# A change to a kernel

A Trainium2 kernel in raw Bass. Each change is traced through the code before it is run; then its result is given, and at the end why.

## The inputs

From the reference program:

~~~python
D_MODEL = 1024
BATCH = 1
SEQ = 512
DEPTH = 2
DEC_BATCH = 8
DEC_SEQ = 1
PAST_LEN = 1024
PAGE_SIZE = 128
DN_HEADS = 4
DN_DK = 128
DN_DV = 128
DN_CONV = 4
DN_CHUNK = 64
DA_HEADS = 4
DA_DH = 64
DA_DV = 2 * DA_DH
FFN_DIM = ((8 * D_MODEL // 3 + 127) // 128) * 128
PLE_DIM = 256
Q_BLOCK = 128
RMS_EPS = 1e-6
DN_QK = DN_HEADS * DN_DK
DN_V = DN_HEADS * DN_DV
DN_CONV_CH = 2 * DN_QK + DN_V
DA_QK = DA_HEADS * 2 * DA_DH
DA_V = DA_HEADS * DA_DV
IN_WIDTHS = (DN_CONV_CH, DN_V, DN_HEADS, DN_HEADS, DA_QK, DA_QK, DA_V, D_MODEL, D_MODEL)
D_IN = DN_CONV_CH + DN_V + 2 * DN_HEADS + 2 * DA_QK + DA_V + 2 * D_MODEL
kernel_name = "hybrid_deltanet_diffattn_macaron_step"
~~~

The reference program's inputs, by name, type and shape:

~~~text
x_prompt: float32 [1, 512, 1024]
x_sample: float32 [8, 1, 1024]
cache_k: float32 [2, 80, 128, 4, 128]
cache_v: float32 [2, 80, 128, 4, 128]
state_delta: float32 [2, 8, 4, 128, 128]
state_conv: float32 [2, 8, 3, 1536]
page_table: int32 [8, 8]
p_prompt: float32 [2, 1, 512, 256]
p_sample: float32 [2, 8, 1, 256]
norm_ffn1: float32 [2, 1024]
ffn1_w1: float32 [2, 1024, 2816]
ffn1_w3: float32 [2, 1024, 2816]
ffn1_w2: float32 [2, 2816, 1024]
norm_mix: float32 [2, 1024]
w_in: float32 [2, 1024, 5640]
dn_conv_w: float32 [2, 4, 1536]
dn_a_log: float32 [2, 4]
dn_dt_bias: float32 [2, 4]
dn_norm: float32 [2, 128]
da_lambda_q1: float32 [2, 64]
da_lambda_k1: float32 [2, 64]
da_lambda_q2: float32 [2, 64]
da_lambda_k2: float32 [2, 64]
da_norm: float32 [2, 128]
w_a: float32 [2, 512, 1024]
w_b: float32 [2, 512, 1024]
w_o: float32 [2, 1024, 1024]
norm_ffn2: float32 [2, 1024]
ffn2_w1: float32 [2, 1024, 2816]
ffn2_w3: float32 [2, 1024, 2816]
ffn2_w2: float32 [2, 2816, 1024]
norm_ple: float32 [2, 1024]
w_ple_gate: float32 [2, 1024, 1024]
w_ple: float32 [2, 256, 1024]
norm_final: float32 [1024]
~~~

## The kernel

This version passes the check below. Parts that the changes do not touch are left out, as marked.

~~~python
import math
from contextlib import ExitStack
import numpy as np
import concourse.bass as bass
from concourse import mybir
ALU = mybir.AluOpType
ACT = mybir.ActivationFunctionType
AXX = mybir.AxisListType.X
F32 = mybir.dt.float32
R32 = mybir.dt.float32r
I32 = mybir.dt.int32
P = 128
# ... lines 13 to 106 left out
        self.sem, self.steps, self.iters, self.bias, self.count = sem, steps, iters, bias, 0
    def at(self, step, layer, i=0):
        n = len(self.steps)
        return layer * (self.iters * n) + i * n + (self.bias + self.steps.index(step) + 1)
# ... lines 111 to 117 left out
def hybrid_trunk(nc, A, O):
    ctx = ExitStack()
    with ctx:
        base = [(nc.sbuf_base + 31) // 32 * 32]
        def at(name, shape, dt, offset):
            return nc.alloc_sbuf_tensor_at(name, shape, dt, offset=offset)
# ... lines 124 to 220 left out
        S, Sd, vn = hr.sb("S", [P, 2, H, P]), hr.sb("Sd", [P, H, P]), hr.sb("vn", [P, 2, 2 * P])
# ... lines 222 to 252 left out
        ps = ctx.enter_context(nc.psum_tensor("ps", [P, 8, 512], F32))
# ... lines 254 to 257 left out
            return ctx.enter_context(nc.semaphore(name))
        NE = 102
        NH = 32
        FREE = 2
        raw_ready = [sem("raw_ready0"), sem("raw_ready1")]
        hi_done = sem("hi_done")
        split_done = sem("split_done")
        block_done = sem("block_done")
        half_done = sem("half_done")
        half_evac = sem("half_evac")
        evac = sem("evac")
        hh_ready = sem("hh_ready")
        h_ready = sem("h_ready")
        h_free = sem("h_free")
        ple_half, pg_ready, sg_ready, x_ready6 = (sem(n) for n in ("ple_half", "pg_ready", "sg_ready", "x_ready6"))
        sq_ready = sem("sq_ready")
        acc_ready = sem("acc_ready")
        sum_ready = sem("sum_ready")
        rt_ready = sem("rt_ready")
        a_done = sem("a_done")
        hl_done, hg_done = sem("hl_done"), sem("hg_done")
        ta_ready, silu_done = sem("ta_ready"), sem("silu_done")
        g_ready, gh_done, gl_done = sem("g_ready"), sem("gh_done"), sem("gl_done")
        outs = sem("outs")
        passed = {n: sem(f"passed_{n}") for n in ("sp", "pe", "dve", "act", "pool")}
        NORMS = 4
        def stand(eng, name):
            eng.sem_inc(passed[name], 1)
        def pair(b):
            return ps[:, b:b + 2, 0:HT]
        def halves(t):
            return t.rearrange("p (a c) -> p a c", a=2)
        def track(name, steps, iters=1, bias=0):
            return Track(sem(name), steps.split(), iters, bias)
        levels = range(1, LV)
        PAGES_HELD = [s * NPAGE + h * 4 + g for h in range(2) for s in range(NSEQ) if h or s > 3 for g in range(4)]
        VALUES = (1, 1, 1, 2, 1, 0, 1, 2, 1, 0, 1, 2, 0, 0, 0, 1, 1, 1)
        loads, late_loads, par_load = sem("loads"), sem("late_loads"), sem("par_load")
        first_hi, first_lo = sem("first_hi"), sem("first_lo")
        x_load = [sem(f"x_load{n}") for n in range(4)]
        start_dve, start_act = sem("start_dve"), sem("start_act")
        y_ready = sem("y_ready")
        half_product, half_evac2, half_gate, half_x, half_sq, half_sum, half_root = (
            sem(n) for n in ("half_product", "half_evac2", "half_gate", "half_x", "half_sq", "half_sum", "half_root"))
        cv_ready = sem("cv_ready")
        cv_done = sem("cv_done")
        cm_load, ba_load, sc_load = sem("cm_load"), sem("ba_load"), sem("sc_load")
        tail_out, s_out, kv_out = (sem(n) for n in ("tail_out", "s_out", "kv_out"))
        st_out = [sem("st_out0"), sem("st_out1")]
        st_load, p_load = [sem("st_load0"), sem("st_load1")], sem("p_load")
        k_load = [sem(f"k_load{n}") for n in range(4)]
        t_pe = track("t_pe", "ba tok gcum sab")
        t_dve = track("t_dve", "csam ba bt ax g kdx sexp sab")
        t_act = track("t_act", "csam w beta softplus decays asam")
        l_act = track("l_act", "sq0 sq1 rt0 rt1", 4)
        l_pe = track("l_pe", "sum0 sum1", 4)
        l_dve = track("l_dve", "n0 n1", 4)
        def per(steps, *of):
            return " ".join(f"{n}{g}" for g in of for n in steps.split())
        lv = " ".join(f"w{l}0 w{l}1 t{l}0 u{l}0 t{l}1 u{l}1" for l in levels[:-1])
        d_pe = track("d_pe", "e0 qk0 x00 x01 kt0 vt0 kt1 vt1 e1 qk1 x10 kt2 vt2 x11 kt3 vt3 u00 t00 u01 t01 "
                     + lv + " w50 w51 u50 u51 kc0 kc1 vn0 ds0 " + " ".join(f"vn{n}" + (f" o{n // 2 - 1}" if n % 2 == 0 else "") + f" ds{n}" for n in range(1, 8)) + " o3")
        d_dve = track("d_dve", "z0 lb0 at0 nt0 qd00 z1 qd01 ke0 kd0 ke1 kd1 lb1 at1 nt1 qd10 qd11 ke2 kd2 ke3 kd3 t00 t01 "
                      + " ".join(f"t{l}0 t{l}1" for l in levels[:-1]) + " kc0 kc1 " + " ".join(f"vn{n} s{n} sd{n}" for n in range(7)) + " vn7 s7")
        d_act = track("d_act", "l0 x00 x01 vt0 vt1 l1 x10 x11 vt2 vt3 u00 u01 "
                      + " ".join(f"w{l}0 w{l}1 u{l}0 u{l}1" for l in levels) + " o0 o1 o2 o3")
        d_pool = track("d_pool", " ".join(f"m{l}0 m{l}1" for l in range(LV)))
        s_pe = track("s_pe", " ".join(f"q{b} r{b} t{b} o{b}0 o{b}1 o{b}2 o{b}3" for b in range(2)))
        s_dve = track("s_dve", "cols " + " ".join(f"z{b} q{b} u{b} x{b} m{b} o{b}0 o{b}1 o{b}2 o{b}3" for b in range(2)))
        s_pool = track("s_pool", "a0 a1")
        q_pe = track("q_pe", "k0 k1 own " + " ".join(f"k{j}" for j in range(2, 16)) + " p " + " ".join(f"v{j}" for j in range(16)) + " so")
        q_dve = track("q_dve", "qz own k0 max c pz o")
        q_act = track("q_act", "exp os")
        q_pool = track("q_pool", "qz pz")
        NI = 4 * H
        def item(i):
# ... lines 334 to 342 stand in the diff
        n_pe = track("n_pe", " ".join(f"sum{k}" for k in range(8)))
        n_dve = track("n_dve", " ".join(f"y{k} yl{k}" for k in range(8)))
        g_act = track("g_act", " ".join(f"s{n}" for n in range(8)) + " h0 h1 h2 h3")
        g_dve = track("g_dve", "m0 l0 m1 l1 m2 l2 m3 l3")
        p_act = track("p_act", "hi")
        p_dve = track("p_dve", "lo")
        e_act = track("e_act", "s", 4)
        e_dve = track("e_dve", "x", 4)
        block = ctx.enter_context(nc.Block())
        def page_index(sp_, n):
            return sp_.value_load(pages[0:1, n:n + 1], min_val=0, max_val=A["cache_v"].shape[1] - 1)
        def cache_pages(sp_, cache, L, t, known):
            s, half = (t % NSEQ, t // NSEQ) if t < 16 else ((t - 16) // 2, t % 2)
            for g in range(4):
                n = s * NPAGE + half * 4 + g
                pg = known[n] if n in known else page_index(sp_, n)
                sp_.dma_start(kb[t % 4][:, g, :], cache[L, bass.ds(pg, 1)].rearrange("o p c -> p (o c)")
                              ).then_inc(k_load[t % 4], 16)
        def cache_ready(eng, L, t):
            eng.wait_ge(k_load[t % 4], (L * 8 + t // 4 + 1) * 64)
        @block.sync
        def _(sp_):
            def load(L, n, p, src, cols=2048):
                sp_.wait_ge(split_done, L * NB + (n + 1))
                half = cols // 2
                for a0 in (0, half):
                    sp_.dma_start(raw[:, p, a0:a0 + half], src[:, a0:a0 + half]).then_inc(raw_ready[p], 16)
            def dyn(w, L, i):
                return w[L, bass.ds(i, 1)].rearrange("o p c -> p (o c)")
            def ffn(L, nb, up, down, first=0):
                with sp_.Fori(first, KF // 2) as i:
                    for p in range(2):
                        load(L, nb + 2 * i + p, p, dyn(up, L, 2 * i + p))
                with sp_.Fori(0, KD) as i:
                    for hf in range(2):
                        load(L, nb + KF + 2 * i + hf, hf, dyn(down, L, 2 * i + hf), cols=11 * P)
            def seq(L, n0, n1):
                for n in range(n0, n1):
                    load(L, n, n % 2, A["w_in"][L, n - B_IN])
            def state_load(L, b):
                sp_.dma_start(st[b][:, :, :], A["state_delta"][L, 4 * b:4 * b + 4].rearrange("s h k v -> k s h v")
                              ).then_inc(st_load[b], 16)
            def state_store(L, b):
                sp_.wait_ge(s_dve.sem, s_dve.at(f"o{b}3", L))
                sp_.dma_start(O["delta_sample"][L, 4 * b:4 * b + 4].rearrange("s h k v -> k s h v"), st[b][:, :, :]
                              ).then_inc(st_out[b], 16)
            def x_in(n):
                sp_.dma_start(X[:, 2 * n:2 * n + 2, :], A["x"][:, 2 * n:2 * n + 2, :]).then_inc(x_load[n], 16)
            load(0, 0, 0, A["ffn1_up"][0, 0])
            sp_.dma_start(par[:, :], A["par"][:, 0:G_LAM]).then_inc(par_load, 16)
            x_in(0)
            for n in range(1, 4):
                x_in(n)
            sp_.dma_start(CC[:, :], A["const_core"]).then_inc(loads, 16)
            load(0, 1, 1, A["ffn1_up"][0, 1])
            sp_.dma_start(lrow[:, :], A["par"][:, G_LAM:NG]).then_inc(late_loads, 16)
            sp_.dma_start(pages[:, :], A["page_table"].rearrange("(o s) g -> o (s g)", o=1)).then_inc(late_loads, 16)
            for L in range(DEPTH):
                ffn(L, 0, A["ffn1_up"], A["ffn1_down"], first=1)
                seq(L, B_IN, B_IN + 2)
                sp_.wait_ge(evac, L * NE + (FREE + 30))
                sp_.dma_start(CM[:, :], A["const_mix"]).then_inc(cm_load, 16)
                sp_.dma_start(scin[:, :, :], A["state_conv"][L]).then_inc(sc_load, 16)
                sp_.dma_start(wba[:, :, :], A["w_ba"][L]).then_inc(ba_load, 16)
                seq(L, B_IN + 2, B_IN + 10)
                sp_.wait_ge(t_dve.sem, t_dve.at("csam", L))
                sp_.wait_ge(sc_load, L * 16 + 16)
                sp_.dma_start(O["conv_tail"][L], rawtail[:, :, :]).then_inc(tail_out, 16)
                sp_.dma_start(O["conv_old"][L], scin[:, :, 8:24]).then_inc(tail_out, 16)
                if L == 0:
                    sp_.wait_ge(late_loads, 32)
                known = {}
                for n in range(4):
                    seq(L, B_IN + 10 + n, B_IN + 11 + n)
                    known.update((m, page_index(sp_, m)) for m in PAGES_HELD[n * len(PAGES_HELD) // 4:(n + 1) * len(PAGES_HELD) // 4])
                sp_.wait_ge(evac, L * NE + 42 + FREE)
# ... lines 419 to 442 left out
                sp_.wait_ge(d_dve.sem, d_dve.at("s7", L))
# ... lines 444 to 446 left out
                sp_.wait_ge(a_pe.sem, a_pe.at("at33", L))
                load(L, B_GATE + 1, 1, A["w_gate"][L, 1])
                sp_.wait_ge(a_pe.sem, a_pe.at("out3", L))
# ... lines 450 to 500 left out
        def _(pe):
# ... lines 502 to 593 left out
            for L in range(DEPTH):
# ... lines 595 to 624 left out
                nc.tensor.matmul(ps[0:NSEQ, 6, 64:72], BA[:, SEQ:T], CC[:, C_FOLD:C_FOLD + 2 * H], start=True, stop=True
                                 ).then_inc(t_pe.on("tok", L), 1)
# ... lines 627 to 647 left out
                def decay(G):
                    pe.wait_ge(d_dve.sem, d_dve.at(f"z{G}", L))
# ... lines 650 to 654 left out
                def grams(G):
                    if G:
                        pe.wait_ge(d_dve.sem, d_dve.at("nt0", L))
# ... lines 658 to 674 left out
                def tokens(p):
# ... lines 676 to 678 left out
                    else:
                        pe.wait_ge(d_dve.sem, d_dve.at(f"kd{p - 2}", L))
                        pe.wait_ge(d_act.sem, d_act.at(f"vt{p - 2}", L))
                    for v in range(2):
# ... lines 683 to 686 left out
                        last.then_inc(d_pe.on(f"vt{p}" if v else f"kt{p}", L), 1)
# ... lines 688 to 694 left out
                def invert_first(G):
                    pe.wait_ge(d_pool.sem, d_pool.at(f"m0{G}", L))
                    if G:
                        pe.wait_ge(d_dve.sem, d_dve.at("kd3", L))
                        pe.wait_ge(d_act.sem, d_act.at("vt2", L))
                    else:
                        pe.wait_ge(d_act.sem, d_act.at("x11", L))
                        pe.wait_ge(d_dve.sem, d_dve.at("nt1", L))
# ... lines 703 to 706 left out
                def invert_low(l, G):
                    pe.wait_ge(d_pool.sem, d_pool.at(f"m{l}{G}", L))
                    pe.wait_ge(d_dve.sem, d_dve.at(f"t{l - 1}{G}", L))
# ... lines 710 to 759 left out
                def key(t):
# ... lines 761 to 764 left out
                    elif s == 0:
                        pe.wait_ge(q_dve.sem, q_dve.at("qz", L))
                        pe.wait_ge(d_dve.sem, d_dve.at("nt1", L))
# ... lines 768 to 772 left out
                def probs():
                    pe.wait_ge(q_dve.sem, q_dve.at("c", L))
                    pe.wait_ge(d_dve.sem, d_dve.at("kc0", L))
# ... lines 776 to 778 left out
                def value(j):
                    s, half = j // 2, j % 2
                    cache_ready(pe, L, 16 + j)
                    if j == 0:
                        pe.wait_ge(q_dve.sem, q_dve.at("pz", L))
                        pe.wait_ge(s_dve.sem, s_dve.at("o13", L))
                    for g in range(4):
                        last = nc.tensor.matmul(ps[32 * g:32 * g + 32, 3, :], Pz[:, 4 * half + g, 32 * s:32 * s + 32], kb[j % 4][:, g, :],
                                                start=j == 0, stop=j == 15)
                    last.then_inc(q_pe.on(f"v{j}", L), 1)
                def sample_out():
                    pe.wait_ge(q_act.sem, q_act.at("os", L))
                    for h in range(H):
                        last = nc.tensor.matmul(ps[:, 3, h * NSEQ:(h + 1) * NSEQ], Osb[:, h * P:(h + 1) * P],
                                                CM[:, M_SEL + h * NSEQ:M_SEL + (h + 1) * NSEQ], start=True, stop=True)
                    last.then_inc(q_pe.on("so", L), 1)
                def att_tok(h):
                    if h:
                        pe.wait_ge(a_act.sem, a_act.at(f"at{h - 1}3", L))
                    else:
                        pe.wait_ge(q_dve.sem, q_dve.at("max", L))
                    for t in range(4):
                        last = tr(ps[:, 6, t * P:(t + 1) * P], U[:, U_V + h, t * P:(t + 1) * P])
                    last.then_inc(a_pe.on(f"vt{h}", L), 1)
                def att_scores(h, q):
                    n = (q + 1) * P
                    if h or q:
                        pe.wait_ge(a_dve.sem, a_dve.at(f"max{h}{q - 1}" if q else f"max{h - 1}3", L))
                    else:
                        pe.wait_ge(d_dve.sem, d_dve.at("kc0", L))
                    for m in range(2):
                        r = slice(HD * m, HD * (m + 1))
                        last = nc.tensor.matmul(ps[:, 4 + m, 0:n], U[r, U_Q + h, q * P:(q + 1) * P], U[r, U_K + h, 0:n],
                                                start=True, stop=True)
                    last.then_inc(a_pe.on(f"score{h}{q}", L), 1)
                def att_tr(h, q):
                    pe.wait_ge(a_dve.sem, a_dve.at(f"attn{h}{q}", L))
                    pe.wait_ge(a_act.sem, a_act.at(f"at{h}{q - 1}" if q else f"vt{h}", L))
                    for t in range(q + 1):
                        last = tr(ps[:, 6, t * P:(t + 1) * P], sc[:, q % 2, 0, t * P:(t + 1) * P])
                    last.then_inc(a_pe.on(f"at{h}{q}", L), 1)
                def att_out(h):
                    pe.wait_ge(a_act.sem, a_act.at(f"at{h}3", L))
                    if h:
                        pe.wait_ge(a_act.sem, a_act.at(f"out{h - 1}", L))
                    else:
                        pe.wait_ge(q_dve.sem, q_dve.at("pz", L))
                    for t in range(4):
                        last = nc.tensor.matmul(ps[:, 7, t * P:SEQ], vtok[:, h % 2, t * P:(t + 1) * P], aT[:, t, t * P:SEQ],
                                                start=t == 0, stop=t == 3)
                    last.then_inc(a_pe.on(f"out{h}", L), 1)
                def scan_new(n):
                    G, x = n // 4, n % 4
                    if n:
                        pe.wait_ge(d_dve.sem, d_dve.at(f"s{n - 1}", L))
                    else:
                        pe.wait_ge(d_dve.sem, d_dve.at("kc1", L))
                        pe.wait_ge(d_act.sem, d_act.at("u51", L))
                    for a in range(2):
                        for h in (2 * a, 2 * a + 1):
                            b = part(h % 2)
                            last = nc.tensor.matmul(ps[b, 0, wide(0, h)], Ui[b, G, cell(x, h)], Vt[b, n // 2, wide(n % 2, h)],
                                                    start=True, stop=n == 0)
                        if n:
                            for h in (2 * a, 2 * a + 1):
                                last = nc.tensor.matmul(ps[part(h % 2), 0, wide(0, h)], U[:, 4 + h, CH * n:CH * (n + 1)],
                                                        S[:, n % 2, turn(h), :], start=False, stop=True)
                    last.then_inc(d_pe.on(f"vn{n}", L), 1)
                def scan_state(n):
                    pe.wait_ge(d_dve.sem, d_dve.at(f"vn{n}", L))
                    if n % 2 == 0 and n:
                        pe.wait_ge(d_act.sem, d_act.at(f"o{n // 2 - 1}", L))
                    for h in range(H):
                        b = part(h % 2)
                        last = nc.tensor.matmul(ps[:, 1 + h % 2, wide(0, h)], Kd[b, n // 2, wide(n % 2, h)], vn[b, n % 2, wide(0, h)],
                                                start=True, stop=True)
                    last.then_inc(d_pe.on(f"ds{n}", L), 1)
                def scan_out(n):
                    G, x, y = n // 4, n % 4, n % 2
                    def out(h):
                        return ps[:, 1 + h % 2, 256 + h // 2 * P + CH * y:256 + h // 2 * P + CH * (y + 1)]
                    for a in range(2):
                        if n:
                            for h in (2 * a, 2 * a + 1):
                                nc.tensor.matmul(out(h), S[:, n % 2, turn(h), :], U[:, h, CH * n:CH * (n + 1)], start=True, stop=False)
                        for h in (2 * a, 2 * a + 1):
                            b = part(h % 2)
                            last = nc.tensor.matmul(out(h), vn[b, n % 2, wide(0, h)], attnT[b, G, cell(x, h)], start=n == 0, stop=True)
                    if y:
                        last.then_inc(d_pe.on(f"o{n // 2}", L), 1)
                decay(0)
                grams(0)
                expand(0, 0)
                block_low(L, 51, 43, 7)
                expand(0, 1)
                tokens(0)
                tokens(1)
                decay(1)
                grams(1)
                expand(1, 0)
                tokens(2)
                expand(1, 1)
                tokens(3)
                key(0)
                invert_first(0)
                key(1)
                own_score()
                state_read(0)
                key(2)
                invert_first(1)
                state_back(0)
                key(3)
                for l in levels:
                    invert_low(l, 0)
                    if l < LV - 1:
                        key(3 * l + 1)
                    else:
                        state_outer(1, 1)
                    if l == 2:
                        state_outer(0, 2)
                    elif l == 3:
                        state_read(1)
                    invert_low(l, 1)
                    if l == 1:
                        state_turn(0)
                    elif l == 4:
                        state_turn(1)
                    if l < LV - 1:
                        key(3 * l + 2)
                    if l == 1:
                        state_outer(0, 0)
                    invert(l, 0)
                    if l == 1:
                        state_outer(0, 1)
                    elif l == 2:
                        state_outer(0, 3)
                    elif l == 3:
                        state_back(1)
                    elif l == 4:
                        state_outer(1, 0)
                    else:
                        state_outer(1, 2)
                    if l < LV - 1:
                        key(3 * l + 3)
                    invert(l, 1)
                kcd(0)
                kcd(1)
                att_tok(0)
# ... lines 927 to 932 stand in the diff
                        att_tr(*divmod(i - 2, 4))
                    if i < NI:
                        if i % 2:
                            scan_state(i // 2)
                        else:
                            scan_new(i // 2)
                    if i > 1 and i % 2 == 0 and i <= NI:
                        scan_out(i // 2 - 1)
# ... lines 941 to 947 stand in the diff
                sample_out()
                pe.wait_ge(d_dve.sem, d_dve.at("s7", L))
                pe.wait_ge(d_act.sem, d_act.at("o3", L))
                def head_sum(k):
                    pe.wait_ge(n_act.sem, n_act.at(f"sq{k}", L))
                    if k > 1:
                        pe.wait_ge(n_act.sem, n_act.at(f"rt{k - 2}", L))
                    else:
                        pe.wait_ge(a_act.sem, a_act.at("out3", L))
                    for c in range(2):
                        last = nc.tensor.matmul(ps[:, 4 + 2 * (k % 2) + c, 0:HT], ones, tb[:, k % 2, c * HT:(c + 1) * HT],
                                                start=True, stop=True)
                    last.then_inc(n_pe.on(f"sum{k}", L), 1)
                def gate_mid(j):
                    head_sum(j)
                    if j == 0:
                        pe.wait_ge(q_dve.sem, q_dve.at("o", L))
                for j in range(8):
                    block_low(L, B_GATE + j, 44 + j, 8 + j, mid=lambda: gate_mid(j))
                pe.wait_ge(n_dve.sem, n_dve.at("yl3", L))
                pe.wait_ge(evac, L * NE + (52 + FREE))
                for t, (i, j) in enumerate(AB):
                    n = B_GATE + 8 + i
                    if j == 0:
                        split_ready(L, n)
                    elif i == 0:
                        pe.wait_ge(n_dve.sem, n_dve.at("yl7", L))
                    banks_ready(L, 52 + t)
                    product(n % 2, 256, 4, 2, Yh, Yl, 4 * (t % 2), k0=4 * j, at=1024 * j, done=block_done if j else a_done)
                for i in range(4):
                    block8(L, B_O + i, 60 + i, i % 2, None, rh=Mh, rl=Ml,
                           before=(lambda k: pe.wait_ge(g_dve.sem, g_dve.at(f"l{k // 2}", L))) if i == 0 else None)
                ffn(L, B_UP2, 64, 2, 1)
                pe.wait_ge(p_dve.sem, p_dve.at("lo", L))
                stand(pe, "pe")
                for i in range(4):
                    if i % 2 == 0:
                        split_ready(L, B_PLE + i // 2)
                    banks_ready(L, 94 + i)
                    product(i // 2, 512, 2, 2, PTh, PTl, 4 * (i % 2), at=256 * (i % 2), done=block_done if i % 2 else a_done)
                def ple_sum(k):
                    if k == 5:
                        banks_ready(L, 99)
                        norm_sum(L, 3)
                for i in range(4):
                    split_ready(L, B_PLE + 2 + i)
                    banks_ready(L, 98 + i)
                    if i == 1:
                        pe.wait_ge(rt_ready, L * NORMS + 4)
                    if i < 3:
                        product(i % 2, 256, KD, 2, Hh, Hl, 4 * (i % 2), before=None if i else ple_sum)
                    else:
                        product(1, 256, KD, 1, Hh, Hl, 4, done=ple_half)
                        if L + 1 < DEPTH:
                            product(1, 256, KD, 1, Hh, Hl, 6, at=P, each=h_free)
            for c in range(2):
                for k in range(KD):
                    o = k * 256 + P
                    h, l = whi[:, 1, o:o + P], wlo[:, 1, o:o + P]
                    for n, (w, x) in enumerate(((h, Hh), (h, Hl), (l, Hh))):
                        last = nc.tensor.matmul(ps[:, 6 + c, 0:HT], w, x[:, k, c * HT:(c + 1) * HT],
                                                start=k == 0 and n == 0, stop=k == KD - 1 and n == 2)
                last.then_inc(half_product, 1)
            for c in range(2):
                pe.wait_ge(half_evac2, c + 1)
                pe.wait_ge(acc_ready, DEPTH * NH - 1)
                nc.tensor.matmul(ps[:, 6 + c, 0:HT], ones, acc[:, c * HT:(c + 1) * HT], start=True, stop=False)
                pe.wait_ge(half_sq, c + 1)
                nc.tensor.matmul(ps[:, 6 + c, 0:HT], ones, ta[:, 1, c * HT:(c + 1) * HT], start=False, stop=True
                                 ).then_inc(half_sum, 1)
        def split_chunk_act(act, L, nj, m, par, ready):
            ready()
            act.wait_ge(h_ready, L * NH + KD * nj + m + 1)
            nc.scalar.activation(ta[:, par, :], Xc(m), ACT.Square).then_inc(sq_ready, 1)
            nc.scalar.activation(col(Hh, m), Xc(m), ACT.Copy, scale=gain(L, nj, m)).then_inc(hh_ready, 1)
        def split_chunk_dve(dve, L, nj, m, par):
# ... lines 1024 to 1038 left out
        def _(act):
# ... lines 1040 to 1095 left out
            for L in range(DEPTH):
# ... lines 1097 to 1152 left out
                def decay(G):
                    act.wait_ge(d_pe.sem, d_pe.at(f"e{G}", L))
                    if G:
                        act.wait_ge(d_dve.sem, d_dve.at("nt0", L))
# ... lines 1157 to 1159 left out
                def expand(G, b):
                    act.wait_ge(d_pe.sem, d_pe.at(f"x{G}{b}", L))
                    if G or b:
                        act.wait_ge(d_dve.sem, d_dve.at("qd00" if b and not G else f"qd{G}0" if b else "qd01", L))
                    A_(Eb[:, :], ps[:, 7, :], ACT.Exp).then_inc(d_act.on(f"x{G}{b}", L), 1)
                def values(p):
                    act.wait_ge(d_pe.sem, d_pe.at(f"vt{p}", L))
                    A_(Vt[:, p, :], ps[:, 1 + 2 * (p % 2), :], ACT.Copy).then_inc(d_act.on(f"vt{p}", L), 1)
# ... lines 1168 to 1176 left out
                def att_tok(h):
                    act.wait_ge(a_pe.sem, a_pe.at(f"vt{h}", L))
                    if h > 1:
                        act.wait_ge(a_pe.sem, a_pe.at(f"out{h - 2}", L))
                    A_(vtok[:, h % 2, :], ps[:, 6, :], ACT.Copy).then_inc(a_act.on(f"vt{h}", L), 1)
                def att_exp(h, q):
                    n = (q + 1) * P
                    act.wait_ge(a_dve.sem, a_dve.at(f"max{h}{q}", L))
# ... lines 1185 to 1188 left out
                def att_tr(h, q):
                    act.wait_ge(a_pe.sem, a_pe.at(f"at{h}{q}", L))
                    A_(aT[:, 0:q + 1, q * P:(q + 1) * P], ps[:, 6, 0:(q + 1) * P].rearrange("p (t c) -> p t c", c=P), ACT.Copy
                       ).then_inc(a_act.on(f"at{h}{q}", L), 1)
                def att_out(h):
                    act.wait_ge(a_pe.sem, a_pe.at(f"out{h}", L))
# ... lines 1195 to 1225 left out
                for i in range(NI + 2):
                    if i >= 6 and i % 4 == 2:
                        att_out((i - 6) // 4)
                    if i > 1:
                        att_tr(*divmod(i - 2, 4))
                    if i > 1 and i % 4 == 0:
                        scan_out(i // 4 - 1)
                    if i < NI:
                        if i > 1 and i % 4 == 1:
                            att_tok(i // 4)
                        att_exp(*divmod(i, 4))
                        if i in (9, 11, 13):
                            normal((i - 9) // 2)
                    elif i == NI:
# ... lines 1240 to 1338 left out
        def _(pool):
# ... lines 1340 to 1355 left out
            for L in range(DEPTH):
# ... lines 1357 to 1361 left out
                def mask(l, G):
# ... lines 1363 to 1365 left out
                    else:
                        pool.wait_ge(d_dve.sem, d_dve.at(f"nt{G}", L))
# ... lines 1368 to 1389 left out
                for h in range(H):
                    if h > 1:
                        pool.wait_ge(a_dve.sem, a_dve.at(f"max{h - 2}3", L))
                    elif h == 0:
                        pool.wait_ge(d_dve.sem, d_dve.at("kc1", L))
# ... lines 1395 to 1398 left out
        def _(dve):
# ... lines 1400 to 1476 left out
            for L in range(DEPTH):
# ... lines 1478 to 1539 left out
                dve.wait_ge(t_pe.sem, t_pe.at("tok", L))
# ... lines 1541 to 1578 left out
                def spread(G):
# ... lines 1580 to 1582 left out
                    TT(z, inner(g), rows(M_UPC), ALU.mult).then_inc(d_dve.on(f"z{G}", L), 1)
                def decays(G):
# ... lines 1585 to 1587 left out
                    TT(flat(Lb[:, :]), flat(Lx[:, :]), inner(negb[:, 2 * G:2 * G + 2, :]), ALU.mult).then_inc(d_dve.on(f"lb{G}", L), 1)
                    dve.wait_ge(d_pe.sem, d_pe.at(f"qk{G}", L))
                    gram = ps[:, 5:7, :].rearrange("p y (z a c) -> p (y z) a c", a=2, c=CH)
                    TT(flat(attnT[:, G, :]), flat(Lx[:, :]), gram[:, :, 0], ALU.mult).then_inc(d_dve.on(f"at{G}", L), 1)
                    dve.drain()
                    TT(flat(NT[:, G, :]), flat(Lb[:, :]), gram[:, :, 1], ALU.mult).then_inc(d_dve.on(f"nt{G}", L), 1)
                def queries(G, b):
                    dve.wait_ge(d_act.sem, d_act.at(f"x{G}{b}", L))
                    q = U[:, b:4:2, 256 * G:256 * (G + 1)].rearrange("p a (x c) -> p a x c", x=4)
                    TT(q, q, grid(Eb[:, :]), ALU.mult).then_inc(d_dve.on(f"qd{G}{b}", L), 1)
                def keys(p):
                    dve.wait_ge(d_pe.sem, d_pe.at(f"kt{p}", L))
                    k = bank4(2 * (p % 2))
                    TT(Ke[:, p, :].rearrange("p (h c) -> p h c", h=H), k, col4(egn[:, p, :]), ALU.mult).then_inc(d_dve.on(f"ke{p}", L), 1)
                    TT(Kd[:, p, :].rearrange("p (h c) -> p h c", h=H), k, col4(ekd[:, p, :]), ALU.mult).then_inc(d_dve.on(f"kd{p}", L), 1)
                def level(l, G):
                    dve.wait_ge(d_pe.sem, d_pe.at(f"t{l}{G}", L))
                    V.tensor_copy(Tm[:, G, :], ps[:, TB[G], :]).then_inc(d_dve.on(f"t{l}{G}", L), 1)
                def kcd(G):
# ... lines 1607 to 1610 left out
                    last.then_inc(d_dve.on(f"kc{G}", L), 1)
# ... lines 1612 to 1700 left out
                def att_max(h, q):
                    n = (q + 1) * P
                    dve.wait_ge(a_pe.sem, a_pe.at(f"score{h}{q}", L))
                    if q > 1:
                        dve.wait_ge(a_pe.sem, a_pe.at(f"at{h}{q - 2}", L))
                    elif h:
                        dve.wait_ge(a_pe.sem, a_pe.at(f"at{h - 1}{q + 2}", L))
                    if q == 0:
                        dve.wait_ge(a_pool.sem, a_pool.at(f"b{h}", L))
                    for m in range(2):
                        V.tensor_tensor_reduce(out=sc[:, q % 2, m, 0:n], in0=bias[h % 2][:, SEQ - n:SEQ], in1=ps[:, 4 + m, 0:n],
                                               scale=1.0, scalar=NEG, op0=ALU.add, op1=ALU.max, accum_out=mx[:, q % 2, m:m + 1])
                    dve.drain()
                    V.tensor_scalar(nm[:, q % 2, :], mx[:, q % 2, :], -SCALE, None, ALU.mult).then_inc(a_dve.on(f"max{h}{q}", L), 1)
                def att_probs(h, q):
                    n, j = (q + 1) * P, q % 2
                    dve.wait_ge(a_act.sem, a_act.at(f"exp{h}{q}", L))
                    V.reciprocal(rc[:, j, :], sm[:, j, :])
                    dve.drain()
                    TT(rc[:, j, 1:2], rc[:, j, 1:2], nlam[:, :], ALU.mult)
                    V.tensor_scalar(sc[:, j, 0, 0:n], sc[:, j, 0, 0:n], rc[:, j, 0:1], None, ALU.mult)
                    dve.drain()
                    V.scalar_tensor_tensor(out=sc[:, j, 0, 0:n], in0=sc[:, j, 1, 0:n], scalar=rc[:, j, 1:2], in1=sc[:, j, 0, 0:n],
                                           op0=ALU.mult, op1=ALU.add).then_inc(a_dve.on(f"attn{h}{q}", L), 1)
                def scan_new(n):
                    dve.wait_ge(d_pe.sem, d_pe.at(f"vn{n}", L))
                    b = beta[:, n // 2, 2 * (n % 2):2 * (n % 2) + 2]
                    TT(vn[:, n % 2, :].rearrange("p (a c) -> p a c", a=2), ps[:, 0, 0:256].rearrange("p (a c) -> p a c", a=2), col4(b), ALU.mult
                       ).then_inc(d_dve.on(f"vn{n}", L), 1)
                def scan_state(n):
                    dve.wait_ge(d_pe.sem, d_pe.at(f"ds{n}", L))
                    ds = ps[:, 1:3, 0:256].rearrange("p r (a c) -> p r a c", a=2)
                    new = (Sfin[:, :, :] if n == 7 else S[:, (n + 1) % 2, :, :]).rearrange("p (r a) c -> p r a c", r=2)
                    sd = Sd[:, :, :].rearrange("p (r a) c -> p r a c", r=2)
                    if n:
                        last = TT(new, sd, ds, ALU.add)
                    else:
                        last = V.tensor_copy(new, ds)
                    last.then_inc(d_dve.on(f"s{n}", L), 1)
                    if n < 7:
                        dve.drain()
                        TT(sd, new, dl[:, :, n + 1, :].unsqueeze(3).broadcast_to([P, 2, 2, P]), ALU.mult).then_inc(d_dve.on(f"sd{n}", L), 1)
                dve.drain()
                spread(0)
                dve.drain()
                V.tensor_copy(dq[:, :, :, 1], U[:, 0:4, SEQ:T].rearrange("p h s -> p s h"))
                V.tensor_copy(dq[:, :, :, 0], U[:, 4:8, SEQ:T].rearrange("p h s -> p s h"))
                V.tensor_copy(dv[:, :, :], U[:, 8:12, SEQ:T].rearrange("p h s -> p s h"))
                dve.drain()
                TT(bk[:, :, :], dq[:, :, :, 0], sab[:, 1, :, :], ALU.mult)
                TT(qk[:, :, :], dq[:, :, :, 0], dq[:, :, :, 1], ALU.mult).then_inc(s_dve.on("cols", L), 1)
                query_mask()
                low_u(6)
                decays(0)
                queries(0, 0)
                low_u(7)
                spread(1)
                queries(0, 1)
                for p in range(2):
                    keys(p)
                decays(1)
                queries(1, 0)
                queries(1, 1)
                for p in range(2, 4):
                    keys(p)
                state_spread(0)
                level(0, 0)
                state_copy(0)
                level(0, 1)
                own_sum()
                state_new(0)
                for l in levels:
                    if l == 1:
                        state_rows(0)
                        state_add(0, 0)
                    elif l == 2:
                        scores(0)
                        state_add(0, 2)
                    if l == 3:
                        state_copy(1)
                    if l < LV - 1:
                        level(l, 0)
                    if l == 1:
                        state_add(0, 1)
                    elif l == 2:
                        state_add(0, 3)
                        state_spread(1)
                    elif l == 3:
                        state_new(1)
                    elif l == 4:
                        state_add(1, 0)
                    if l < LV - 1:
                        level(l, 1)
                    if l == 3:
                        state_rows(1)
                scores(1)
                state_add(1, 1)
                state_add(1, 2)
                coefs()
                kcd(0)
                kcd(1)
                state_add(1, 3)
                prob_mask()
                dve.wait_ge(st_out[0], L * 16 + 16)
# ... lines 1805 to 1818 stand in the diff
                for m in range(KD):
                    dve.wait_ge(hg_done, L * KD + m + 1)
                    if m == 3:
                        dve.wait_ge(d_pe.sem, d_pe.at("o3", L))
                    V.scalar_tensor_tensor(out=Hl[:, m, :], in0=X[:, m, :], scalar=gain(L, 1, m), in1=Hh[:, m, :].bitcast(F32),
                                           op0=ALU.mult, op1=ALU.subtract).then_inc(hl_done, 1)
                dve.wait_ge(q_pe.sem, q_pe.at("v15", L))
                lo(L, B_GATE + 1, 1)
                dve.wait_ge(q_pe.sem, q_pe.at("so", L))
                TT(aq[:, :, :], U[:, U_V:U_V + 4, SEQ:T], po[:, :, :].rearrange("p s h -> p h s"), ALU.mult)
                dve.drain()
                TT(U[:, U_Q:U_Q + 4, SEQ:T], aq[:, :, :], ps[:, 3, 0:32].rearrange("p (h s) -> p h s", h=H), ALU.add
                   ).then_inc(q_dve.on("o", L), 1)
                dve.wait_ge(kv_out, L * 16 + 16)
                dve.wait_ge(tail_out, L * 32 + 32)
                dve.wait_ge(s_out, L * 32 + 32)
                dve.wait_ge(st_out[1], L * 16 + 16)
                def gate_half(j, m):
                    if m:
                        done(L, B_GATE + j)
                    else:
                        dve.wait_ge(half_done, L * 16 + (9 + j))
                    TT(halves(sg[:, j % 2, 2 * (j // 2) + m, :]), pair(2 * m), halves(R[:, :]), ALU.mult
                       ).then_inc(evac if m else half_evac, 1)
                def head_norm(k):
                    y = U[:, 8 + k if k < 4 else U_Q + k - 4, :]
                    dve.wait_ge(n_act.sem, n_act.at(f"rt{k}", L))
                    V.reciprocal(ta[:, k % 2, :], ta[:, k % 2, :])
                    dve.drain()
                    last = V.scalar_tensor_tensor(out=y, in0=y, scalar=gains[:, 72 + L:73 + L] if k < 4 else gda[:, 0:1],
                                                  in1=ta[:, k % 2, :], op0=ALU.mult, op1=ALU.mult)
                    if k < 4:
                        dve.drain()
                        last = TT(y, y, U[:, U_Z + k, :], ALU.mult)
                    last.then_inc(n_dve.on(f"y{k}", L), 1)
                def head_low(k):
                    y = U[:, 8 + k if k < 4 else U_Q + k - 4, :]
                    dve.wait_ge(n_act.sem, n_act.at(f"yh{k}", L))
                    TT(Yl[:, k, :], y, Yh[:, k, :].bitcast(F32), ALU.subtract).then_inc(n_dve.on(f"yl{k}", L), 1)
                for j in range(8):
                    gate_half(j, 0)
                    if j:
                        head_low(j - 1)
                    gate_half(j, 1)
                    head_norm(j)
                    lo(L, B_GATE + 2 + j, j % 2)
                head_low(7)
                for t, (i, j) in enumerate(AB):
                    if j:
                        done(L, B_GATE + 8 + i)
                    else:
                        dve.wait_ge(a_done, L * 6 + (i + 1))
                    dve.wait_ge(g_act.sem, g_act.at(f"s{2 * i + j}", L))
                    for q in range(2):
                        x = sg[:, j, 2 * i + q, :]
                        last = TT(halves(x), pair(4 * (t % 2) + 2 * q), halves(x), ALU.mult)
                    last.then_inc(evac, 1)
                    if j:
                        dve.drain()
                        x = sg[:, 0, 2 * i:2 * i + 2, :]
                        TT(x, x, sg[:, 1, 2 * i:2 * i + 2, :], ALU.add).then_inc(g_dve.on(f"m{i}", L), 1)
                        lo(L, B_GATE + 10 + i, i % 2)
                        dve.wait_ge(g_act.sem, g_act.at(f"h{i}", L))
                        TT(Ml[:, 2 * i:2 * i + 2, :], x, Mh[:, 2 * i:2 * i + 2, :].bitcast(F32), ALU.subtract
                           ).then_inc(g_dve.on(f"l{i}", L), 1)
                for i in range(4):
                    done(L, B_O + i)
                    for q in range(2):
                        m = 2 * i + q
                        last = TT(halves(Xc(m)), pair(4 * (i % 2) + 2 * q), halves(Xc(m)), ALU.add)
                    last.then_inc(evac, 1)
                    lo(L, B_O + 2 + i, i % 2)
                    for q in range(2):
                        split_chunk_dve(dve, L, 2, 2 * i + q, q)
                norm_rec(L, 2)
                ffn(L, B_UP2, 64, 2, 1)
# ... lines 1895 to 1993 left out
    both = np.stack([a["dn_a_log"], a["dn_dt_bias"]])
# ... lines 1995 to 2043 left out
~~~

## The check

Each version is built for the chip and then run in the instruction-level simulator with its race detector on. The run must end, and the outputs must be finite and agree with the reference within bounds. A version can fail by a data race, a semaphore race, a deadlock, NaN or inf, wrong values, a read of memory that it has not written, or a refusal by the build. The simulator fills memory that was never written with NaN and refuses most reads of bytes that still belong to an earlier tile.

## Change 1, to the kernel above

~~~diff
--- before.py
+++ after.py
@@ -334,9 +334,9 @@
             return f"{i // 4}{i % 4}"
         def stage(i, turned, tok, now, out):
             return ((f" {out}{(i - 6) // 4}" if i >= 6 and i % 4 == 2 else "") + (f" {turned}{item(i - 2)}" if i > 1 else "")
-                    + (f" {tok}{i // 4}" if i < NI and i % 4 == 1 and i > 1 else "") + (f" {now}{item(i)}" if i < NI else ""))
-        a_pe = track("a_pe", "vt0" + "".join(stage(i, "at", "vt", "score", "out") for i in range(NI + 2)) + " out3")
-        a_dve = track("a_dve", " ".join((f"attn{item(i - 1)} " if i else "") + (f"max{item(i)}" if i < NI else "") for i in range(NI + 1)))
+                    + (f" {tok}{i // 4}" if i < NI and i % 4 == 1 and i > 1 else "") + (f" {now}{item(i)}" if now and i < NI else ""))
+        a_pe = track("a_pe", "vt0" + "".join((f" score{item(i)}" if i < NI else "") + stage(i, "at", "vt", "", "out") for i in range(NI + 2)) + " out3")
+        a_dve = track("a_dve", " ".join((f"max{item(i)}" if i < NI else "") + (f" attn{item(i - 1)}" if i else "") for i in range(NI + 1)))
         a_act = track("a_act", "vt0" + "".join(stage(i, "at", "vt", "exp", "out") for i in range(NI + 2)) + " out3")
         a_pool = track("a_pool", " ".join(f"b{h}" for h in range(H)))
         n_act = track("n_act", " ".join(f"rt{k - 1} sq{k} yh{k - 1}" if k else "sq0" for k in range(8)) + " rt7 yh7")
@@ -927,6 +927,8 @@
                 state_outer(1, 3)
                 probs()
                 for i in range(NI + 2):
+                    if i < NI:
+                        att_scores(*divmod(i, 4))
                     if i >= 6 and i % 4 == 2:
                         att_out((i - 6) // 4)
                     if i > 1:
@@ -941,7 +943,6 @@
                     if i < NI:
                         if i > 1 and i % 4 == 1:
                             att_tok(i // 4)
-                        att_scores(*divmod(i, 4))
                     for j in range(sum(VALUES[0:i]), sum(VALUES[0:i + 1])):
                         value(j)
                 att_out(H - 1)
@@ -1805,14 +1806,14 @@
                 dve.wait_ge(d_pe.sem, d_pe.at("u51", L))
                 for i in range(NI + 1):
                     if i < NI:
+                        att_max(*divmod(i, 4))
+                    if i:
+                        att_probs(*divmod(i - 1, 4))
+                    if i < NI:
                         if i % 2:
                             scan_state(i // 2)
                         else:
                             scan_new(i // 2)
-                    if i:
-                        att_probs(*divmod(i - 1, 4))
-                    if i < NI:
-                        att_max(*divmod(i, 4))
                 dve.wait_ge(q_pe.sem, q_pe.at("v13", L))
                 dve.wait_ge(split_done, L * NB + (B_GATE + FREE))
                 lo(L, B_GATE, 0)
~~~

### Trace

1. Hunks in order.
 - `stage` skips `now` when it is empty.
 - `a_pe` puts `score{i}` ahead of out/at/vt of trip i.
 - `a_dve` becomes max(i), attn(i-1).
 - PE issues `att_scores(i)` at the top of trip i (banks 4, 5).
 - The old PE call is removed.
 - DVE runs `att_max(i)`, `att_probs(i-1)`, then the scan op. These touch sc, mx, nm, sm, rc, vn, S, Sd and banks 0, 1, 2, 4, 5.

2. Do the names match the increments? NI = 16.
 - PE trip 0 is score00. Trip 2 is score02, at00. Trip 5 is score11, at03, vt1. Trip 6 is score12, out0, at10. Trips 16 and 17 give at32 and at33, then out3.
 - The new string gives exactly these, after vt0.
 - DVE gives max00; max01 attn00; ...; max33 attn32; attn33. The double blank at i=16 vanishes in `split()`.
 - ACT's track still passes "exp", so it is unchanged. All counts agree.

3. Is there a cycle?
 - PE score(i) waits max(i-1), from DVE trip i-1. PE at(i-2) waits attn(i-2), also DVE trip i-1, and ACT's at(i-3).
 - DVE max(i) waits score(i) and at(i-2), both in PE trip i ahead of its scan op.
 - At i=5, q=1, h=1, the wait is `at{h - 1}{q + 2}` = at03, issued in PE trip 5 after score11. It needs attn03 from DVE trip 4.
 - attn(i-1) waits exp(i-1), whose own wait is max(i-1).
 - Scan: PE trip 3's ds1 needs vn1 from DVE trip 2. PE trip 4's vn2 needs s1 from DVE trip 3. DVE's own scan op waits on PE trip i.
 - Last: score33 waits max32, max33 waits at31, attn33 waits exp33. Every edge points to an earlier trip or an earlier place, so no cycle appears.

4. Are banks 4 and 5 overwritten too early? Score(i) waits max(i-1), whose increment follows both reductions reading them. Nothing in attn reads PSUM, so moving score(i) ahead of at(i-2) is covered.

5. Does the first score lose protection?
 - Formerly `scan_new(0)` came first, with waits on kc1 and u51. Now score00 follows `probs()` and has only `d_dve.at("kc0", L)`.
 - The PE bank numbers of kcd and invert are left out. Printed waits give hints: `invert_first(0)` waits x11 and nt1 (banks 7 and 5), while `invert_first(1)` waits kd3 and vt2 (banks 2 and 1). Probs and scores wait kc0, while bank 0's first scan waits kc1.
 - This fits G=0 holding 4, 5, 7 and G=1 holding 0, 1, 2. No printed line puts kc1 or u51 in bank 4 or 5, though the left-out lines keep this from being settled fully.

6. Can max(i) overwrite sc early? It writes sc[i%2]. The previous user is item i-2, whose transpose is waited on by name, and that transpose waited attn(i-2). attn(i-1), now after max(i), uses the other parity. Closed by `a_pe.at(f"at{h}{q - 2}", L)`.

7. What of nm, sm, mx and rc? max(i) rewrites nm[i%2], read by exp(i-2). attn(i-2) in DVE trip i-1 already waited exp(i-2). exp(i) rewrites sm[i%2] only after max(i), whose count includes attn(i-2). Drains in each att_max stand between same-engine reuses of mx and rc.

8. Is the scan still separated on DVE? The Trainium skill's Vector page says the pipeline flush does not make a same-engine read-after-write safe. sd{n-1} at trip 2n-1 writes Sd, and s{n} at trip 2n+1 reads it. Max and probs of the trips between contain `dve.drain()`. vn and S readers on PE wait the named d_dve values, so they do not lean on max. Overwrites wait vn{n} or ds{n}, later on PE than the old reads; the skill's TensorE page has matmuls completing in program order.

9. Does any waiter use max as a proxy for the scan? Pool waits max{h-2}3 for a bias buffer that only max reads. ACT att_exp waits max(i), and its `scan_out` reads against d_pe. The body of `normal` is left out. After the loop, s7 now comes later than max33, so PE's wait before `head_sum` in banks 4 to 7 grows stronger.

10. The first DVE trip: att_max(0) no longer follows the vn0 wait. The u51 wait, score00 and `a_pool` b0 remain, and b0 follows kc1. Any alias of sc is not printed.

11. aT and vtok: out0 in PE trip 6 still precedes at10, which ACT waits before overwriting aT. The vt and out order is kept.

12. Weighing: no fault found. The riskiest access is score00 into banks 4 and 5 without kc1/u51, covered by its kc0 wait if the inferred bank split holds. The forecast is a pass, with the remaining doubt on a bank race there.

Verdict before the run: it passes the check (chance of passing: 84 in 100).

### Result

The version failed with a data race.

~~~text
PsumBankConflict: PSUM bank conflict (core 0): PE WRITE(ps) and the earlier DVE READ(ps) both use PSUM bank 1, partitions 0-31, and nothing orders them: the earlier instruction is DVE instruction #560 and engine PE is only synchronized with DVE instructions through #559.
Prior Instruction I-18672 : DVE TensorTensor wait:S[d_pe]>=69 out=[dt.float32@Sfin_119_set:[[512, 128], [1, 512]]] in=[dt.float32@Sd_130_set:[[512, 128], [1, 512]], dt.float32@ps_set+512:[[4096, 128], [512, 2], [1, 256]]] op=AluOpType.add  update:S[d_dve]++1
Current Instruction I-6589 :  PE Matmult out=[dt.float32@ps_set+832:[[4096, 128], [1, 64]]] in=[dt.float32@U_69_set+448:[[14560, 128], [1, 64]], dt.float32@S_129_set+512:[[1024, 128], [1, 128]]] start_tensor_calc=True stop_tensor_calc=False tile_size=(128, 128) tile_position=(0, 0) 
~~~

## Trying a fix

The message pairs a PE write with an earlier DVE read in bank 1. The DVE side writes `Sfin` after `d_pe` 69, which recounts to `ds7`: it is `s7`. The PE side's 832 is bank 1, column 320, and U offset 448 is 64 * 7: it is `scan_out(7)`, in PE trip 16. Earlier `scan_out(n)` calls follow `scan_new(n + 1)`, which waits `s{n}`; no `scan_new(8)` exists. The old DVE trip 15 ran `scan_state(7)` before `att_probs(14)`, so PE's wait for `attn32` in trip 16 covered `s7`. The change's move of the DVE scan block behind `att_probs` removed that cover. Disjoint columns do not separate accesses to one bank. A direct wait for `s7` in `scan_out` supplies the order and keeps the new schedule. The other printed PE scan calls name their waits.

~~~diff
--- before.py
+++ after.py
@@ -856,4 +856,6 @@
                 def scan_out(n):
                     G, x, y = n // 4, n % 4, n % 2
+                    if n == 7:
+                        pe.wait_ge(d_dve.sem, d_dve.at("s7", L))
                     def out(h):
                         return ps[:, 1 + h % 2, 256 + h // 2 * P + CH * y:256 + h // 2 * P + CH * (y + 1)]
~~~

The wait orders both banks' reads by `s7` before every matmul of `scan_out(7)`, and ACT's `o3` read follows through `d_pe`. No cycle arises: `s7` needs `ds7`, `max33` and `attn32`, all fed by PE work before trip 16. No semaphore count changes. The remaining risk is a left-out ACT body, such as `normal`, that used `max` to cover a DVE scan operation; the printed waits give no sign of one, so a pass is likely. Chance of passing: 87 in 100.

The patched version passed the check.

The run confirms that the direct wait for `s7` cures the fault. Every matmul of `scan_out(7)` writes bank 1 or 2; the overlap of that call with `s7` is given up. The patched version was not run on a chip. The cause says "The other printed PE scan calls name their waits"; `scan_out(n)` for n below 7 names none and relies on `scan_new(n + 1)`.

## Why change 1 failed

The deciding rule, from the message and the Trainium skill's PSUM page, is that order is owed per bank and quadrant, not per address. Before the change, program order on DVE put `s7` ahead of `attn32`, whose count PE awaited in `att_tr(3, 2)` before `scan_out(7)`. By that page a real overlap raises `PSUM_COLLISION` and can corrupt the read, so a chip can be harmed; whether the two overlap in time there was not run.

The trace in hindsight. Step 8 went wrong. It says the PE readers of `vn` and `S` "wait the named d_dve values", but `scan_out` reads both and has no wait of its own. Its sentence on overwrites holds for `vn` and `S`. It treated data dependencies of the scan only and never asked about the PSUM writes of `scan_out`, which go to the upper half of banks 1 and 2. Step 9 asked the right kind of question, but only about `max` as a proxy. The reordered signal that mattered was `attn`.

Walking PE's trip 16 would have shown it: `if i > 1 and i % 2 == 0 and i <= NI:` still admits `scan_out`, while `if i < NI:` drops `scan_new`. Step 12 therefore named the wrong riskiest access, score00.

To carry over. When work is reordered on one engine, list for each moved instruction which later waits on another engine covered it only by queue position, and test the loop's last trip, where a neighbour's wait can disappear. Compare PSUM accesses by bank and quadrant, not by columns.
